# A change to a kernel

A Trainium2 kernel in Tile. Each change is traced through the code before it is run; then its result is given, and at the end why.

## The inputs

From the reference program:

~~~python
D_MODEL = 1024
BATCH = 1
SEQ = 4096
DEPTH = 1
D_MIX = D_MODEL
NORM_EPS = 1e-6
GLA_HEADS = 4
GLA_DK = 64
GLA_DV = 128
GLA_KW = GLA_HEADS * GLA_DK
GLA_VW = GLA_HEADS * GLA_DV
GLA_GATE_RANK = 16
GLA_TAU = 16.0
GLA_CHUNK = 64
RWKV_HEAD = 64
RWKV_W = D_MIX - GLA_VW
RWKV_HEADS = RWKV_W // RWKV_HEAD
RWKV_DECAY_RANK = 64
RWKV_A_RANK = 64
RWKV_GN_EPS = 64e-5
GLA_SPLITS = (GLA_KW, GLA_KW, GLA_VW, GLA_GATE_RANK, GLA_VW)
RWKV_SHIFT_SPLITS = (RWKV_W, RWKV_W, RWKV_W, RWKV_DECAY_RANK, RWKV_A_RANK)
GLA_IN = sum(GLA_SPLITS)
RWKV_SHIFT_W = sum(RWKV_SHIFT_SPLITS)
RWKV_IN = RWKV_SHIFT_W + RWKV_W
IN_WIDTH = GLA_IN + RWKV_IN
kernel_name = "hymba_gla_rwkv7_hybrid"
_drawn_inputs = setup_inputs
def setup_inputs(seed: int = 0) -> dict:
    key = jax.random.key(seed)
    ks = jax.random.split(key, 20)
    n = jax.random.normal
    L = DEPTH
    return {
        "x": n(ks[0], (BATCH, SEQ, D_MODEL), jnp.float32),
        "norm_w": 1.0 + 0.05 * n(ks[1], (L, D_MODEL), jnp.float32),
        "w_in": n(ks[2], (L, D_MODEL, IN_WIDTH), jnp.float32) * D_MODEL ** -0.5,
        "gla_gate_up": n(ks[3], (L, GLA_GATE_RANK, GLA_KW), jnp.float32) * GLA_GATE_RANK ** -0.5,
        "gla_gate_bias": 0.1 * n(ks[4], (L, GLA_KW), jnp.float32),
        "gla_norm_w": 1.0 + 0.05 * n(ks[5], (L, GLA_DV), jnp.float32),
        "rwkv_mu": jax.random.uniform(ks[6], (L, RWKV_SHIFT_W), jnp.float32),
        "rwkv_w0": jax.random.uniform(ks[7], (L, RWKV_W), jnp.float32, -6.0, -1.0),
        "rwkv_w_up": 0.1 * n(ks[8], (L, RWKV_DECAY_RANK, RWKV_W), jnp.float32),
        "rwkv_a0": 0.1 * n(ks[9], (L, RWKV_W), jnp.float32),
        "rwkv_a_up": 0.1 * n(ks[10], (L, RWKV_A_RANK, RWKV_W), jnp.float32),
        "rwkv_k_k": 0.85 + 0.05 * n(ks[11], (L, RWKV_W), jnp.float32),
        "rwkv_k_a": 1.0 + 0.05 * n(ks[12], (L, RWKV_W), jnp.float32),
        "rwkv_r_k": 0.1 * n(ks[13], (L, RWKV_HEADS, RWKV_HEAD), jnp.float32),
        "rwkv_ln_w": 1.0 + 0.05 * n(ks[14], (L, RWKV_W), jnp.float32),
        "rwkv_ln_b": 0.02 * n(ks[15], (L, RWKV_W), jnp.float32),
        "w_out": n(ks[16], (L, D_MIX, D_MODEL), jnp.float32) * D_MIX ** -0.5,
        "final_norm_w": 1.0 + 0.05 * n(ks[17], (D_MODEL,), jnp.float32),
    }
def setup_inputs(seed=0):
    import zlib
    import numpy as np
    out = dict(_drawn_inputs(seed))
    spreads = {}
    factors = {'gla_gate_bias': 3.511,
     'gla_norm_w': 2.685,
     'rwkv_w_up': 4.182,
     'rwkv_a0': 4.006,
     'rwkv_k_k': 3.057,
     'rwkv_k_a': 2.926,
     'rwkv_ln_w': 3.357,
     'rwkv_ln_b': 7.878}
    for name, (base, spread) in spreads.items():
        noise = np.random.default_rng([zlib.crc32(name.encode()), seed]).standard_normal(out[name].shape)
        drawn = base * np.exp(spread * noise) if base else spread * noise
        out[name] = __import__('jax').numpy.asarray(drawn.astype(out[name].dtype))
    for name, factor in factors.items():
        out[name] = (out[name] * factor).astype(out[name].dtype)
    return out
~~~

## The kernel

This version passes the check below. Parts that the changes do not touch are left out, as marked.

~~~python
import heapq
import math
from contextlib import ExitStack
import concourse.bass as bass
import concourse.tile as tile
from concourse import bass_isa, mybir
from concourse.masks import make_identity
from concourse._compat import with_exitstack
F32 = mybir.dt.float32
F16 = mybir.dt.float16
I32 = mybir.dt.int32
U8 = mybir.dt.uint8
# ... lines 13 to 15 left out
PSUM = bass.MemoryType.PSUM
DRAM = bass.MemoryType.DRAM
P = 128
DM = 1024
KT = 8
TB = 512
C = 64
# ... lines 23 to 32 left out
DO = 0.3
SO = 0.3
DL = 0.6
WO_ = 6.0
XN_ = 1
SN_ = 2
XL = 0.05
EL = 0.0
PB = {"ch": 1}
NBK = 7
NP_ = 12
KINDS = ((True, "dt.float32", 512), (False, "dt.float32", 512), (False, "dt.float16", 1024), (False, "dt.float16", 2048), (False, "dt.float32", 1024), (False, "dt.float32", 128))
OWN = ("EP", "ch", "x16")
NC = TB // C
DECAY = math.exp(-0.5)
GSC = 2.0 ** -19
W_WA = 0
W_R, W_RK, W_RV, W_RG = 1, 5, 9, 13
W_Q, W_K, W_V, W_GG = 17, 19, 21, 25
NWT = 29
PK_MU = 0
PK_W0 = 13
# ... lines 55 to 68 left out
CK_MC = 128
CK_MG = 256
CK_SM = 384
CK_GM = 896
CK_SEL = 1408
NCK = 1536
@with_exitstack
def hymba_kernel(ctx, tc, xT, wt, wg, wo, wua, gup, pk, ck, out):
# ... lines 77 to 80 left out
    one = ctx.enter_context(tc.tile_pool(name="one", bufs=1))
    wp = ctx.enter_context(tc.tile_pool(name="wp", bufs=1))
    big = ctx.enter_context(tc.tile_pool(name="big", bufs=1))
    un = ctx.enter_context(tc.tile_pool(name="un", bufs=1))
    rt = ctx.enter_context(tc.tile_pool(name="rt", bufs=1))
    dr = ctx.enter_context(tc.tile_pool(name="dr", bufs=1, space=DRAM))
    psp = ctx.enter_context(tc.tile_pool(name="psp", bufs=1, space=PSUM))
    TABLES = ("pkt", "scl", "invs", "hinv", "mu_s", "omu_s", "carry", "wosc", "woinv", "gnh")
# ... lines 89 to 92 left out
    def parts(ap):
        if ap.tensor.name == out.tensor.name or ap.tensor.name.rsplit("_", 1)[0] in TABLES:
# ... lines 95 to 99 left out
        if ap.tensor.name.rsplit("_", 1)[0][:-1] not in FINE:
# ... lines 101 to 121 left out
    class Array:
        def __init__(self):
            self.tile, self.form, self.f32, self.one, self.free, self.clock = {}, None, False, 0.0, 0.0, [0, 0.0, True]
        def put(self, t, d, cols, tiles):
            r, c, f32 = tiles
            form = (r[1] - r[0], c[1] - c[0])
            q = [(i, j) for i in range(r[0], r[1]) for j in range(c[0], c[1])]
            turn = form != self.form
            t = max([t, self.free] + [self.tile.get(k, 0.0) for k in (self.tile if turn else q)]) + 0.09 * turn
            w, k = int(t / 3.413), self.clock
            if w > k[0]:
                k[:] = [w, 0.0, w == k[0] + 1 and k[1] >= 3060]
            k[1] += cols
            d *= 1 if k[2] else 2
            full = len(q) == 16
            if full and f32 == 2:
# ... lines 138 to 146 stand in the diff
        rdy = lambda k: (lambda r: r[0] - 0.1 if r[1] == eng and eng in "VSG" else r[0])(ready.get(k, (0.0, "")))
        t = max([0.0] + [rdy(k) for a in ins for k in parts(a)]
                + [used.get(k, 0.0) for k in parts(out)]
                + [rdy(k) for k in parts(out) if eng != "T"])
        if eng == "T":
            t0, d = array.put(max(t, now[0]), d, cols, tiles)
            t, now[0] = t0, array.free
# ... lines 154 to 168 left out
    last, turn = [None, 0], [0]
    lease, leases, born, kinds, kind_of = {}, [], [], {}, {}
    def whole(ap):
        if ap.tensor.name == out.tensor.name:
            return []
        if ap.tensor.name.rsplit("_", 1)[0] in TABLES or ap.space == DRAM:
# ... lines 175 to 178 left out
    def lend(t):
        name = t.tensor.name
        if name not in kind_of:
            kind = (t.space == PSUM, str(t.dtype), math.prod(t.shape[1:]))
            if t.space == DRAM or kind not in KINDS or name.split("_")[0] in OWN:
# ... lines 184 to 190 left out
    class Step:
        def __init__(self, n, t0, eng, d, lag, cols, tiles, tab, f):
            self.n, self.t0, self.eng, self.d, self.lag, self.f = n, t0, eng, d, lag, f
            self.cols, self.tiles, self.tab, self.on, self.to, self.next = cols, tiles, tab, {}, [], None
            self.form = tiles and (tiles[0][1] - tiles[0][0], tiles[1][1] - tiles[1][0])
# ... lines 196 to 199 left out
    def put(t0, eng, d, lag, cols, tiles, tab, outs, ins, f):
        keys = lambda aps: {k: k in {y for x in aps for y in leased(x)} for a in aps for k in whole(a)}
        ki, ko = keys(ins), keys(outs)
        for k in list(ki) + list(ko):
# ... lines 204 to 233 left out
    def forward(rank, ahead=0.0):
        wait, can, free = {e: [] for e in "VSGTD"}, {e: [] for e in "VSGTD"}, dict.fromkeys("VSGTDH", 0.0)
        pes, tab, run = Array(), 0, None
        left, ready, start = [len(s.on) for s in steps], [0.0] * len(steps), [0.0] * len(steps)
        end = [0.0] * len(steps)
# ... lines 239 to 244 left out
        for _ in steps:
# ... lines 246 to 288 left out
    def backward(end):
        wait, can, free, form = {e: [] for e in "VSGTD"}, {e: [] for e in "VSGTD"}, dict.fromkeys("VSGTD", 0.0), None
        left, ready, late = [len(s.to) for s in steps], [0.0] * len(steps), [0.0] * len(steps)
        for s in steps:
            if not s.to:
                heapq.heappush(wait[s.eng], (0.0, s.n))
        soonest = lambda e: free[e] if can[e] else max(free[e], wait[e][0][0]) if wait[e] else 1e18
        for _ in steps:
            e = min("VSGTD", key=soonest)
            t = soonest(e)
            while wait[e] and wait[e][0][0] <= t:
                n = heapq.heappop(wait[e])[1]
                heapq.heappush(can[e], (-end[n], n))
            s = steps[heapq.heappop(can[e])[1]]
            hold = long = s.d
            if e == "T":
                hold, form = s.d * s.form[0] * s.form[1] / 16 + 0.09 * (s.form != form), s.form
            elif e == "D":
                hold, long = max(0.63, s.d), s.d + 1.28
            free[e], late[s.n] = t + hold, t + long
            for m, lat in s.on.items():
                ready[m.n] = max(ready[m.n], late[s.n] - m.d if lat is None or lat < 0 else late[s.n] + lat)
                left[m.n] -= 1
                if not left[m.n]:
                    heapq.heappush(wait[m.eng], (ready[m.n], m.n))
        return [-t for t in late]
# ... lines 315 to 329 left out
    home, was = [], {}
    def settle(start, end, slip=0.0):
# ... lines 332 to 337 left out
        at = {t.tensor.name: (kind, i) for kind, ts in kinds.items() for i, t in enumerate(ts)}
# ... lines 339 to 341 left out
        else:
# ... lines 343 to 346 left out
            for kind, ts in kinds.items():
                till, new = [{} for _ in ts], {}
                for b in sorted((b for b in live if home[b][0] == kind), key=begin):
                    late = lambda i: max(max(till[i].get(k, 0.0) - t for k, t in opens[b].items()), 0.0)
                    x, _, i = min((late(i), max(till[i].values(), default=0.0), i) for i in range(len(ts)))
# ... lines 352 to 401 left out
                        t0 = account("T", o, ins, d, lag, cols, tiles)
# ... lines 403 to 424 left out
    def after(*what):
        t = 0.0
        for x in what:
            if isinstance(x, tuple):
                r = ring.get((x[0], F32))
                for i in range(x[1] if r else 0):
                    y = r[1][(r[0] + i) % len(r[1])]
                    t = max([t] + [used.get(k, 0.0) for k in parts(y)])
            else:
                t = max([t] + [ready.get(k, (0.0, ""))[0] for k in parts(x)])
        return t + EL
    def spawn(gen, prio):
        streams.append([prio, 0.0, None, gen])
    def run():
        while streams:
            can = [s for s in streams if s[2] is None or s[2]()]
            go = [s for s in can if s[1] <= now[0]]
            if not go:
                now[0] = min(s[1] for s in can)
                continue
            s = min(go, key=lambda s: s[0]() if callable(s[0]) else s[0])
            turn[0] += 1
# ... lines 447 to 452 left out
    V, S, G, T, D = (Engine(n, e) for n, e in (("V", nc.vector), ("S", nc.scalar), ("G", nc.gpsimd), ("T", nc.tensor), ("D", nc.sync)))
    ring = {}
    def sb(pool, shape, dt, tag, bufs=1):
        key = (tag, dt)
        if key not in ring:
            ring[key] = [0, [pool.tile(shape, dt, tag=f"{tag}_{i}", name=f"{tag}_{i}") for i in range(bufs)]]
        r = ring[key]
        t = r[1][r[0] % len(r[1])]
        r[0] += 1
        return t if pool is one else lend(t)
    def tmp():
        return sb(rt, [P, TB], F32, "xr", NXR)
    f4 = lambda t: t.rearrange("p (c t) -> p c t", c=4)
    f3 = lambda t: t.rearrange("p (c t) -> p c t", c=NC)
    xp = [[sb(big, [P, 2, 2, TB], F16, f"x16_{i}_{k}") for k in range(KT // 2)] for i in range(2)]
    x16 = [[x[k // 2][:, k % 2] for k in range(KT)] for x in xp]
    mfree = {k: [lend(big.tile([P, TB], F32, tag=f"mg{k}{i}", name=f"mg{k}{i}")) for i in range(n)] for k, n in NM.items()}
    xfirst = (mfree["g"] + mfree["r"])[:KT]
    wot = lambda: sb(wp, [P, 2, KT, P], F16, "wo", NW["o"])
    gtwo = sb(one, [P, 64], F32, "gtwo")
    G.memset(gtwo, 0.0)
    G.memset(gtwo[:, 16:48], 1.0)
    gones = gtwo[:, 16:48]
    for k in range(KT):
        D.dma_start(xfirst[k], xT[P * k:P * k + P, 0:TB])
# ... lines 478 to 488 stand in the diff
        q = slice(32 * g, 32 * g + 32)
        D.dma_start(sel[q, g, :], ck[q, CK_SEL:CK_SEL + P:64])
    ident = sb(one, [P, P], F32, "ident")
    make_identity(nc, ident)
    uh = [sb(one, [P, 512], F16, f"uh{i}") for i in range(2)]
    ul = sb(one, [P, 512], F16, "ul")
    usc = sb(one, [P, 8], F32, "usc")
    guph = [sb(one, [P, 256], F16, f"gup{i}") for i in range(2)]
    gsc = sb(one, [P, 10], F32, "gsc")
    half_p = sb(one, [P, 12], F32, "half_p")
    V.tensor_scalar_mul(half_p, pkt[:, PK_W0:PK_W0 + 12], 0.5)
    hka = sb(one, [P, 8], F32, "hka")
    V.tensor_scalar_mul(hka[:, 0:4], pkt[:, PK_KA:PK_KA + 4], 0.5)
    V.tensor_scalar(hka[:, 4:8], pkt[:, PK_KA:PK_KA + 4], -0.5, 1.0, ALU.mult, ALU.add)
    omu = sb(one, [P, 13], F32, "omu")
    V.tensor_scalar(omu, pkt[:, PK_MU:PK_MU + 13], -1.0, 1.0, ALU.mult, ALU.add)
    mu_s = sb(one, [P, 13], F32, "mu_s")
    omu_s = sb(one, [P, 13], F32, "omu_s")
    invs = sb(one, [P, 32], F32, "invs")
    hinv = sb(one, [P, 32], F32, "hinv")
    carry = sb(one, [P, 13], F32, "carry")
    V.memset(carry, 0.0)
    gnh = sb(one, [P, 4], F32, "gnh")
    Sst = [sb(one, [P, 64], F32, f"Sst{p}") for p in range(4)]
    Gst = [sb(one, [P, P], F32, f"Gst{j}") for j in range(2)]
    for t in Sst + Gst:
        G.memset(t, 0.0)
# ... lines 516 to 522 stand in the diff
    for t in SC:
        G.memset(t, 0.0)
    def pow2(mx, s_out, i_out):
        b = sb(rt, [P, 4], F32, "pw", 4)
        V.tensor_scalar_max(b[:, 0:1], mx, 1e-30)
        V.tensor_scalar(b[:, 1:2].bitcast(I32), b[:, 0:1].bitcast(I32), 0x7F800000, None, ALU.bitwise_and)
        V.tensor_scalar(s_out.bitcast(I32), b[:, 1:2].bitcast(I32), -1.0, float(268 << 23), ALU.mult, ALU.add)
        V.tensor_scalar(i_out.bitcast(I32), b[:, 1:2].bitcast(I32), float(-(14 << 23)), None, ALU.add)
    def all_max(m, o, st):
        yield after(m)
        ps = yield from need(st)
        T.matmul(ps[:, 0:P], lhsT=m.broadcast_to((P, P)), rhs=ident, start=True, stop=True)
        V.tensor_reduce(o, ps[:, 0:P], op=ALU.max, axis=AX.X)
        rel(st)
# ... lines 537 to 547 left out
    wgs = sb(one, [P, 2, KT, 32], F16, "wgs")
    scl = sb(one, [P, 32], F32, "scl")
    wosc = sb(one, [P, KT], F32, "wosc")
    woinv = sb(one, [P, KT], F32, "woinv")
    nwx = sb(one, [P, 10], F32, "nwx")
    split_done, first, made, got = set(), {}, dict(r=0, g=0), dict(r=0, g=0)
    pair = lambda st: [sb(wp, [P, KT, P], F16, "w" + st, NW[st]) for _ in range(2)]
    def split(src, sc, h, l):
        S.activation(h, src, AF.Copy, scale=sc)
# ... lines 557 to 576 left out
    def split_w(n, i):
        raw, hl = raws[n % 4], hls[n % 2]
        junk = hl.rearrange("p a k t -> p (a k t)").bitcast(F32).rearrange("p (k t) -> p k t", k=KT)
        iv = invs[:, i:i + 1]
# ... lines 581 to 666 left out
    def pbank(tag):
        return sb(psp, [P, TB], F32, tag, PB[tag])
# ... lines 669 to 671 left out
    def rel(st):
        banks.extend(held.pop(st, []))
    def need(st, n=1):
        rel(st)
        while True:
            if len(banks) < n:
                yield lambda: len(banks) >= n
            banks.sort(key=bank_free)
            if len(banks) >= n and bank_free(banks[n - 1]) <= now[0]:
                break
            if len(banks) >= n:
                yield bank_free(banks[n - 1])
        held[st] = [lend(banks.pop(0)) for _ in range(n)]
        return held[st] if n > 1 else held[st][0]
# ... lines 686 to 755 left out
        S.activation(junk[l], WA[l], AF.Abs, accum_out=m[l, 0:1])
        S.activation(WA[h], WA[h], AF.Tanh)
        S.activation(X[0][h], WA[h], AF.Copy, scale=16384.0)
# ... lines 759 to 761 left out
        S.activation(X[1][l], WA[l], AF.Copy, scale=m[l, 2:3])
# ... lines 763 to 771 left out
    lo, hi = slice(0, 64), slice(64, 128)
    def rwkv_ab(u, p, b, xs, LR):
        W = Wt[u % NBUF].rearrange("p c (a t) -> p c a t", a=7)
        nb = Wt[u % NBUF][:, :, 192:320]
# ... lines 776 to 779 left out
        S.activation(rn, rk, AF.Square, scale=pkt[:, PK_KK + p:PK_KK + p + 1])
# ... lines 781 to 784 left out
        S.activation(E, pz, AF.Tanh, scale=LR[1][0], bias=half_p[:, p:p + 1])
        V.tensor_scalar(E, E, 0.5, 0.5, ALU.mult, ALU.add)
        V.tensor_tensor_scan(E, smask, E, 0.0, ALU.mult, ALU.add)
        EP = sb(rt, [P, NC, C + 1], F32, "EP", 1)
# ... lines 789 to 791 left out
        S.activation(E, E, AF.Exp, scale=DECAY)
        EM = f3(E)
        PC = sb(rt, [P, NC, 1], F32, "PC", 3)
        V.tensor_copy(PC, EP[:, :, C:C + 1])
        ta = tA("ta")
        S.activation(ta, pa, AF.Tanh, scale=LR[1][1], bias=half_p[:, 4 + p:5 + p])
# ... lines 798 to 812 left out
        for q_, ob, ok in ((lo, lo, hi), (hi, hi, lo)):
            V.tensor_tensor(bk[q_, :, ok], f3(kf)[q_], EM[q_], ALU.mult)
        V.scalar_tensor_tensor(r, r, pkt[:, PK_RK + p:PK_RK + p + 1], kf, ALU.mult, ALU.mult)
        for e, q_ in enumerate((lo, hi)):
            V.tensor_tensor(W[q_, :, e, :], f3(rn)[q_], EP[q_, :, 0:C], ALU.mult)
        for q_, ob, ok in ((lo, lo, hi), (hi, hi, lo)):
            V.scalar_tensor_tensor(bk[q_, :, ob], f3(ta)[q_], -0.5, EM[q_], ALU.mult, ALU.mult)
        yield after(bk, Wt[u % NBUF][:, :, 0:192])
        for c0 in range(0, NC, 4):
            pe, po = yield from need("r", 2)
            pe, po = f4(pe), f4(po)
# ... lines 824 to 827 left out
            cc = slice(c0, c0 + 4)
            for e, (qb, qk, ps) in enumerate(((lo, hi, pe), (hi, lo, po))):
                for q_, a_ in ((qb, slice(3 + e, 6 + e, 2)), (qk, slice(e, 6 + e, 5))):
                    V.copy_predicated(W[q_, cc, a_, :], mc[q_].rearrange("p c (a t) -> p c a t", a=2),
                                      ps[q_].rearrange("p c (a t) -> p c a t", a=2))
        rel("r")
        hot.pop()
        F = sb(rt, [P, 1024], F32, "f4", 1).rearrange("p (k t) -> p k t", k=32)
        nd = sb(dr, [4, NC, 32, 32], F32, "nd", 8)
        for q in range(4):
            D.dma_start(nd[q].rearrange("c j i -> j c i"), nb[32 * q:32 * q + 32, :, 32 * q:32 * q + 32])
# ... lines 839 to 842 left out
        G.memset(Tc, 0.0)
        for g in range(4):
            G.memset(Tc[32 * g:32 * g + 32].rearrange("p m i -> p (m i)")[:, g:256:36], 1.0)
        E = V if u == 4 * NB - 1 else G
        for j in range(31):
            m, w = j // 4 + 1, 31 - j
            E.tensor_tensor(tm[:, :m, :w], Tc[:, :m, j:j + 1].broadcast_to((P, m, w)),
                            F[:, j:j + 1, j + 1:].broadcast_to((P, m, w)), ALU.mult)
            E.tensor_tensor(Tc[:, :m, j + 1:], Tc[:, :m, j + 1:], tm[:, :m, :w], ALU.add)
# ... lines 852 to 854 left out
        for q in range(4):
            D.dma_start(nb[32 * q:32 * q + 32, :, 32 * q:32 * q + 32],
                              td[:, :, NC * q:NC * q + NC].rearrange("m g c i -> (m g) c i"))
        yield lambda: done["V"] >= u
        v = shift((yield from proj((yield from get_w(W_RV + p, "r")), xs, "r")), 8 + p, tA("v"))
        yield lambda: done["C"] >= u - 1
# ... lines 861 to 863 left out
        S.activation(tg, pg, AF.Tanh, scale=hinv[:, i:i + 1])
        V.scalar_tensor_tensor(tg, tg, 1.0, pg, ALU.add, ALU.mult)
        rel("r")
        yield after(r)
        pst = yield from need("r")
        stat_mm(pst, bones, r)
        brow = sb(rt, [P, P], F32, "nya")
        S.copy(brow, pst[:, 0:P])
# ... lines 872 to 874 left out
        rel("r")
        pt = yield from need("r", 2)
        for c in range(NC):
            T.transpose(f4(pt[c // 4])[:, c % 4, :], bk[:, c, :], ident)
            if c == 3:
                yield now[0]
        for i in range(2):
            S.copy(bk[:, 4 * i:4 * i + 4, :], f4(pt[i]))
        rel("r")
        units[u] = (W, nb, v, bk, PC, bv, tg)
        done["A"] += 1
    def rwkv_i(nb):
        Ta = sb(rt, [P, NC, 32], F32, "Ta", 1)
        Vs = sb(rt, [P, NC, 32], F32, "Vs", 1)
        yield after(nb)
        for q0 in (0, 64):
            V.transpose(Ta[q0:q0 + 32], nb[q0:q0 + 32, :, q0:q0 + 32])
        yield after(Ta)
        pl = (yield from need("i")).rearrange("p (a c t) -> p a c t", a=2, c=NC)
        for c in range(NC):
            for q0 in (0, 64):
                T.matmul(pl[q0 + 32:q0 + 64, 0, c, :], lhsT=nb[q0:q0 + 32, c, q0 + 32:q0 + 64], rhs=Ta[q0:q0 + 32, c, :],
                         start=True, stop=True)
        for q0 in (0, 64):
            V.tensor_copy(Vs[q0 + 32:q0 + 64], pl[q0 + 32:q0 + 64, 0])
        yield after(Vs)
        for c in range(NC):
            for q0 in (0, 64):
                T.matmul(pl[q0:q0 + 32, 1, c, :], lhsT=Vs[q0 + 32:q0 + 64, c, :], rhs=nb[q0 + 32:q0 + 64, c, q0 + 32:q0 + 64],
                         start=True, stop=True)
        for q0 in (0, 64):
            S.copy(nb[q0:q0 + 32, :, q0 + 32:q0 + 64], pl[q0:q0 + 32, 1])
        rel("i")
    def turned(u, state=None):
        yield lambda: u in units
        v = units[u][2]
        yield after(v)
        pv, *py = (yield from need("y", 2)) if state else [(yield from need("y"))]
        pv = pv.rearrange("p (c t) -> p c t", c=NC)
        sv = svs[u] = sb(un, [P, NC, 2, 64], F32, "sv", 2)
        for c in range(NC):
            t_ = slice(C * c, C * c + C)
            if state:
                state(py[0], c)
            T.matmul(pv[hi, c, :], lhsT=v[lo, t_], rhs=c64[lo, :], start=True, stop=True)
            T.matmul(pv[lo, c, :], lhsT=v[hi, t_], rhs=c64[hi, :], start=True, stop=True)
        S.copy(sv[hi, :, 0, :], pv[hi])
        S.copy(sv[lo, :, 1, :], pv[lo])
        done["V"] += 1
        return py
    def rwkv_c(u, p, b, mgt, st_):
        W, nb, _, bkt, PC, bv, tg = st_
        sv = svs.pop(u)
        yield after(nb, bkt, sv)
        st = Sst[p]
        S.copy(sv[lo, 0, 0, :], st[lo])
        V.tensor_copy(sv[hi, 0, 1, :], st[hi])
        S.copy(Ss[:, 0, :], st)
        dd = ((lo, 0), (hi, 1))
        for c in range(NC):
            pc = pbank("ch").rearrange("p (a t) -> p a t", a=8)
            T.matmul(pc[:, 0:2, :], lhsT=W[:, c, 0:2, :].rearrange("p a t -> p (a t)"), rhs=sv[:, c], start=True, stop=True)
            us = sb(rt, [P, 64], F32, "us", 2)
            for q_, e in dd:
                S.copy(us[q_], pc[q_, e, :])
            if c > 0:
                for q_, e in dd:
                    S.copy(Ss[q_, c, :], sv[q_, c, e, :])
            psd = sb(rt, [P, 64], F32, "psd", 2)
            yield after(us) + XL
            T.matmul(pc[:, 2, :], lhsT=nb[:, c, :], rhs=us, start=True, stop=True)
            for q_, e in dd:
                S.copy(sv[q_, c, e, :], pc[q_, 2, :])
            S.activation(psd, Ss[:, c, :], AF.Copy, scale=PC[:, c])
            yield after(sv) + XL
            T.matmul(pc[:, 4:6, :], lhsT=bkt[:, c, :], rhs=sv[:, c], start=True, stop=True)
            for q_, e in dd:
                dst = sv[q_, c + 1, e, :] if c < NC - 1 else st[q_]
                V.scalar_tensor_tensor(dst, pc[q_, 4 + e, :], PC[q_, c], psd[q_], ALU.mult, ALU.add)
            if c < NC - 1:
                yield after(sv, ("ch", 1)) + XL
        def state(py, c):
            for q_, e in dd:
                T.matmul(py[q_, C * c:C * c + C], lhsT=Ss[q_, c, :], rhs=W[q_, c, 2, :], start=c == 0, stop=False)
        if u + 1 < 4 * NB:
            py, = yield from turned(u + 1, state)
        else:
            py = yield from need("y")
            for c in range(NC):
                state(py, c)
        py = py.rearrange("p (c t) -> p c t", c=NC)
        for c in range(NC):
            for q_, e in dd:
                T.matmul(py[q_, c, :], lhsT=sv[:, c, e, :], rhs=W[:, c, 5 + e, :], start=False, stop=c == NC - 1)
        yield lambda: done["C"] == done["CC"]
        y = sb(rt, [P, TB], F32, "cy")
        rs = sb(rt, [P, TB], F32, "crs")
        S.copy(y, py.rearrange("p c t -> p (c t)"))
        rel("y")
# ... lines 974 to 976 left out
    def rwkv_d(p, b, mgt, y, rs, bv, tg):
        yield after(rs)
        pst = yield from need("d")
        stat_mm(pst, bones, rs)
        st = newton(pst[:, 0:P], 1.0 / 64, 64e-5, None, "c")
        if b == NB - 1 and p == 3:
            rs = yield from need("d")
            yield after(st)
            spread(st, rs, 2)
        else:
            rel("d")
            bcast(st, 2, rs, "c")
        V.tensor_tensor(y, y, rs, ALU.mult)
        rel("d")
        V.scalar_tensor_tensor(y, y, pkt[:, PK_LW + p:PK_LW + p + 1], bv, ALU.mult, ALU.add)
        i = W_RG + p
        V.tensor_scalar(y, y, pkt[:, PK_LB + p:PK_LB + p + 1], hinv[:, i:i + 1], ALU.add, ALU.mult)
# ... lines 994 to 997 left out
        done["C"] += 1
    def gla_lr(xs):
        if not done["SU"]:
            yield lambda: done["SU"]
        yield after(wgs, xs[KT - 1])
        pr = yield from need("G")
        for n, (a, c) in enumerate(((0, 0), (0, 1), (1, 0))):
            for k in range(2):
                for g in range(4):
                    T.matmul(pr[32 * g:32 * g + 32, :], lhsT=wgs[:, a, 2 * g + k, :], rhs=xs[2 * g + k][:, c, :],
# ... lines 1008 to 1011 left out
        S.activation(hm, pr, AF.Copy, scale=gsc[:, 9:10])
        V.scalar_tensor_tensor(glr, pr, GSC, hm, ALU.mult, ALU.subtract)
        rel("G")
        return glr
    gla = {}
    def gla_proj(j, b, xs):
        n = 2 * b + j
        tG = lambda tag, n=1: sb(rt, [P, TB], F32, tag, n)
        g = gla[n] = {}
# ... lines 1021 to 1032 stand in the diff
            w = yield from get_w(i)
            yield after(w[0])
            ps = f4((yield from need("g")))
            for t in range(4):
                for m_, (a, c) in enumerate(((0, 0), (0, 1), (1, 0))):
                    if t + m_ > 0:
                        yield after(w[a])
                    for k in range(KT):
                        count["g"] += 0.25
                        T.matmul(ps[:, t, :], lhsT=xs[k][:, c, P * t:P * t + P], rhs=w[a][:, k, :],
                                 start=(m_ == 0 and k == 0), stop=(m_ == 2 and k == KT - 1))
            S.activation(vt[:, :, P * m:P * m + P], ps, AF.Copy, scale=invs[:, i:i + 1])
        rel("g")
        done["GV"] += 1
        for e in range(2):
# ... lines 1048 to 1050 left out
            tg = g[e] = tG("gg", 2)
            S.activation(tg, pg, AF.Tanh, scale=hinv[:, i:i + 1])
            V.scalar_tensor_tensor(tg, tg, 1.0, pg, ALU.add, ALU.mult)
            rel("g")
            done["GG"] += 1
    def gla_pair(j, b, mgt, glr):
        n = 2 * b + j
        tG = lambda tag, n=1: sb(rt, [P, TB], F32, tag, n)
        gb = pkt[:, PK_GB + j:PK_GB + j + 1]
        yield after(glr)
        pz = yield from need("G")
        for i in range(2):
            T.matmul(pz, lhsT=guph[i][:, P * j:P * j + P], rhs=glr, start=i == 0, stop=i == 1)
        bc, ep = tG("gbc"), tG("gep")
        V.tensor_scalar(bc, pz, gsc[:, 5 + j:6 + j], 0.0, ALU.add, ALU.min)
        S.activation(ep, pz, AF.Abs, bias=gb, scale=gsc[:, 4:5])
        S.activation(ep, ep, AF.Exp, scale=-1.0)
# ... lines 1068 to 1132 stand in the diff
        rel("G")
        yield after(*rss)
        pst = yield from need("G")
        for e in range(2):
            stat_mm(pst, gtwo[:, 32 - 32 * e:64 - 32 * e], rss[e], e == 0, e == 1)
        st = newton(pst[:, 0:P], 1.0 / P, 1e-6, None, "g")
        d = sb(dr, [2, 4, P], F32, "bcdh", 8)
        D.dma_start(d.rearrange("h g t -> g h t"), st[0:P:16])
        for e in range(2):
            D.dma_start(rss[e], d[e:e + 1].rearrange("h g t -> h (g t)").broadcast_to((P, TB)))
        rel("G")
        for e in range(2):
            h, o = 2 * j + e, os_[e]
            yield lambda: len(mfree["g"]) > 0 and done["GG"] > 2 * n + e
            V.scalar_tensor_tensor(o, o, gnh[:, h:h + 1], rss[e], ALU.mult, ALU.mult)
# ... lines 1148 to 1153 left out
        S.activation(junk, mgt[k], AF.Abs, accum_out=mgt[KT][:, k:k + 1])
    def out_block(b, mgt):
        am = sb(rt, [P, 4], F32, "oam", 2)
        yield from absmax_scale(mgt[KT], am[:, 0:1], am[:, 1:2], "o")
        mh = x16[b % 2]
        for k in range(KT):
            S.activation(mh[k][:, 0, :], mgt[k], AF.Copy, scale=am[:, 0:1])
            V.scalar_tensor_tensor(mh[k][:, 1, :], mgt[k], am[:, 0:1], mh[k][:, 0, :], ALU.mult, ALU.subtract)
        acc = sb(rt, [P, TB], F32, "xacc")
        for n in range(KT):
# ... lines 1164 to 1169 left out
            V.scalar_tensor_tensor(mgt[n], ps, iv, xr, ALU.mult, ALU.add)
            rel("o")
            if n == 0:
                S.activation(acc, mgt[n], AF.Square)
            else:
                S.activation(xr, mgt[n], AF.Square)
                G.tensor_tensor(acc, acc, xr, ALU.add)
        yield after(acc)
        pst = yield from need("o")
# ... lines 1179 to 1181 left out
        rel("o")
# ... lines 1183 to 1187 left out
    def out_last(b, mgt):
# ... lines 1189 to 1212 left out
        for i in range(2):
# ... lines 1214 to 1222 left out
            for n in range(KT):
                ps = yield from need("o")
                for m, (a, c) in enumerate(((0, 0), (0, 1), (1, 0))):
                    T.matmul(ps, lhsT=ws[i][:, n, a, :], rhs=mh[k][:, c, :], start=m == 0, stop=m == 2)
                V.scalar_tensor_tensor(part[n], ps, iv[:, 1 + i, n:n + 1], part[n], ALU.mult, ALU.add)
# ... lines 1228 to 1230 left out
            for n in range(len(sq)):
                yield after(sq[n])
                stat_mm(pst, gones, sq[n], n == 0, n == KT - 1)
            rel("o")
        rs = newton(pst[:, 0:P], 1.0 / DM, 1e-6, None, "g")
        pb = yield from need("o")
        yield after(rs)
# ... lines 1238 to 1242 left out
    done = dict.fromkeys(("A", "C", "G", "GE", "GV", "GG", "GH", "I", "CC", "O", "X", "W", "SU", "N", "V"), 0)
# ... lines 1244 to 1248 left out
    def setup():
        D.dma_start(bones, ck[:, CK_BONES:CK_BONES + 32])
        raw = sb(rt, [P, 1024], F32, "f4", 1).rearrange("p (k t) -> p k t", k=KT)[:, :, 0:16]
        D.dma_start(raw, wg)
        iv = invs[:, NWT:NWT + 1]
# ... lines 1254 to 1261 left out
        V.tensor_reduce(gsc[:, 2:3], ident.rearrange("p (g t) -> p g t", t=32)[:, :, 0:16], op=ALU.add, axis=AX.XY)
        V.tensor_scalar(gsc[:, 9:10], gsc[:, 2:3], -GSC, GSC, ALU.mult, ALU.add)
# ... lines 1264 to 1267 left out
        V.tensor_scalar(gsc[:, 7:8].bitcast(I32), gsc[:, 4:5].bitcast(I32), -1.0, float(254 << 23), ALU.mult, ALU.add)
        V.tensor_scalar_mul(gsc[:, 5:7], pkt[:, PK_GB:PK_GB + 2], gsc[:, 7:8])
        for i, t in enumerate(("crs", "qi")):
            q = slice(64 * i, 64 * i + 64)
            ur = sb(rt, [P, TB], F32, t)
            for h in range(2):
                D.dma_start(ur[64 * h:64 * h + 64], wua[64 * i:64 * i + 64])
            yield from absmax_scale(ur, usc[:, 2 * i:2 * i + 1], usc[:, 2 * i + 1:2 * i + 2], "W")
            S.activation(uh[i], ur, AF.Copy, scale=usc[:, 2 * i:2 * i + 1])
            V.scalar_tensor_tensor(ul[q], ur[q], usc[q, 2 * i:2 * i + 1], uh[i][q], ALU.mult, ALU.subtract)
            V.tensor_scalar_mul(usc[:, 4 + i:5 + i], usc[:, 2 * i + 1:2 * i + 2], 0.5 / 16384 if i == 0 else 0.5)
        D.dma_start(c64, ck[:, CK_C64:CK_C64 + 64])
# ... lines 1280 to 1294 stand in the diff
            load_raw(n, o[n])
        for n, i in enumerate(o):
            if n == 0:
                yield lambda: done["N"] > 0
            if n == XN_:
                yield lambda: done["X"] > 0
# ... lines 1301 to 1310 left out
            yield max(after(hls[(n + WA_) % 2]), now[0] + (WB_ if i < NWT else WO_))
# ... lines 1312 to 1316 left out
    def stream_a():
        for b in range(NB):
            yield lambda: done["X"] > b
            xs = x16[b % 2]
# ... lines 1321 to 1337 left out
    def stream_p():
        for b in range(NB):
            yield lambda: done["X"] > b
            for j in range(2):
                yield lambda: done["GH"] >= 4 * b + 2 * j
                yield from gla_proj(j, b, x16[b % 2])
    def stream_g():
        for b in range(NB):
            yield lambda: done["X"] > b
            glr = yield from gla_lr(x16[b % 2])
            for j in range(2):
                yield from gla_pair(j, b, mgts[b], glr)
            done["G"] += 1
    def stream_o():
        for b in range(NB):
            if b < NB - 1:
                yield lambda: done["C"] >= 4 * b + 4 and done["G"] > b and done["X"] >= b + 2
                yield from out_block(b, mgts[b])
            else:
                yield lambda: done["C"] >= 4 * b + 2 and done["G"] > b and done["A"] == 4 * NB
                yield from out_last(b, mgts[b])
            done["O"] += 1
    with tc.manual_schedule(engines={getattr(mybir.EngineType, e) for e in ("PE", "DVE", "Activation", "Pool", "SP")}):
        late = {"r": lambda: 2.5 if hot else 10 + count["r"] / (17 * 24) - DL * (count["r"] >= 17 * 24 * (NB - 1)), "g": lambda: 10 + count["g"] / (12 * 24) + DP,
                "o": lambda: 10 + count["o"] // (8 * 24) + count["o"] % (8 * 24) / (8 * 24) * SO + DO}
        for prio, gen in ((0, stream_x()), (1, stream_w()), (2, stream_c()), (3, stream_i()), (4, stream_g()),
                          (late["r"], stream_a()), (late["o"], stream_o()), (late["g"], stream_p())):
            spawn(gen, prio)
        run()
        settle([s.n for s in steps], None)
        start, end = forward([s.t0 for s in steps])
# ... lines 1369 to 1375 stand in the diff
            for slip in (5.0, 0.0):
                home[:] = kept
# ... lines 1378 to 1384 stand in the diff
    import numpy as np
    f = lambda n: np.asarray(d[n])[0]
    x = np.asarray(d["x"])[0]
    w = f("w_in")
    RW = 1552
    cols = [np.r_[RW + 1536:RW + 1664]]
# ... lines 1391 to 1399 left out
    col = lambda a: np.asarray(a).reshape(-1, P).T
# ... lines 1401 to 1406 left out
    ck = np.zeros((P, NCK), np.float32)
    ck[:64, CK_BONES] = 1
    ck[64:, CK_BONES + 16] = 1
    ck[:, CK_GONES:CK_GONES + 32] = 1
    ck[:, CK_C64:CK_C64 + 64] = np.tile(np.eye(64) - 1.0 / 64, (2, 1))
    j, t = i[:, None] % 64, np.arange(64)[None]
    ck[:, CK_MC:CK_MC + 64] = t > j
    ck[:, CK_MC + 64:CK_MC + 128] = t >= j
    ck[:, CK_MG:CK_MG + 128] = i[None] >= i[:, None]
    ck[i % 32 == 0, CK_SEL:CK_SEL + 64] = 1
    ck[i % 32 == 16, CK_SEL + 64:CK_SEL + 128] = 1
    ck[:, CK_SM:CK_SM + TB] = np.arange(TB) % C != 0
    ck[:, CK_GM:CK_GM + TB] = np.arange(TB) % P != 0
    return {"xT": x.T, "wt": wt, "wg": wg, "wo": wo, "wua": wua, "gup": f("gla_gate_up"), "pk": pk, "ck": ck}
def kernel(**inputs):
# ... lines 1422 to 1438 left out
    return _np.ascontiguousarray(got.T)[None]
~~~

## The check

Each version is built for the chip and then run in the instruction-level simulator with its race detector on. The run must end, and the outputs must be finite and agree with the reference within bounds. A version can fail by a data race, a semaphore race, a deadlock, NaN or inf, wrong values, a read of memory that it has not written, or a refusal by the build. The simulator fills memory that was never written with NaN and refuses most reads of bytes that still belong to an earlier tile. Tile gives a tile its slot at its first write; tiles of one tag take their slots in the order in which the code first writes them, while other ready work may be reordered; a deadlock over slots is found when the kernel is built. The race detector takes semaphore waits and drains, with what follows from them, as order. Queue order serves between TensorE's matmuls and transposes, except in the row-tile case below; on another engine it does not order a compute instruction's write after an earlier compute instruction's read, whatever the distance. It also counts as data races, when nothing orders them, two engines on one PSUM bank and 32-partition quadrant, reads included; two matmuls from different row tiles of one tiling mode into one bank and quadrant; and two Pool instructions in which different Q7 cores both read or both write the same 16 partitions, the cores being counted from each operand's start partition. A wait on an engine's compute instruction covers its earlier compute instructions. Most reads of SBUF or PSUM bytes last written under another tensor's name are refused, padding included.

## Change 1, to the kernel above

~~~diff
--- before.py
+++ after.py
@@ -138,9 +138,9 @@
                 load = 0.107 * (c[1] - c[0]) / 4
                 d = max(0.0, load - self.one) + max(d / 2, load) + d / 2
             for k in q:
-                self.tile[k] = t + (d if full or not f32 or form == (2, 2) else 0.66 * d)
+                self.tile[k] = t + (d if full or not f32 or form in ((2, 2), (1, 1)) else 0.66 * d)
             self.form, self.f32, self.one = form, f32 > 0, d / max(f32, 1)
-            self.free = t + (d if full or turn and f32 else d / 2 if f32 and form not in ((4, 1), (2, 2)) else 0.014)
+            self.free = t + (d if full or turn and f32 else d / 2 if f32 and form not in ((4, 1), (2, 2), (1, 1)) else 0.014)
             return t, d
     array = Array()
     def account(eng, out, ins, d, lag, cols=0, tiles=None):
@@ -478,11 +478,9 @@
     pkt = sb(one, [P, NPK], F32, "pkt")
     D.dma_start(pkt, pk)
     mc = sb(one, [P, 4, P], U8, "mc")
-    mg = sb(one, [P, 4, P], U8, "mg")
     bones = sb(one, [P, 32], F32, "bones")
     c64 = sb(one, [P, 64], F32, "c64")
     smask = sb(one, [P, TB], U8, "smask")
-    gmask = sb(one, [P, TB], U8, "gmask")
     sel = sb(one, [P, 4, 2], F32, "sel")
     G.memset(sel, 0.0)
     for g in range(4):
@@ -516,7 +514,7 @@
     NBUF = 2
     Wt = [sb(un, [P, NC, 448], F32, f"W{i}") for i in range(NBUF)]
     Ss = sb(un, [P, NC, 64], F32, "Ss")
-    SC = [sb(un, [P, 4, P], F32, f"SC{i}") for i in range(2)]
+    SC = [sb(un, [P, 4, C], F32, f"SC{i}") for i in range(2)]
     for i in range(NBUF):
         for c in range(NC):
             (G if c % 2 else V).memset(Wt[i][:, c], 0.0)
@@ -1021,12 +1019,12 @@
         i = W_K + j
         pkk = yield from proj((yield from get_w(i)), xs)
         yield lambda: done["GE"] > n
-        ki = g["ki"] = f4(tG("ki"))
-        V.scalar_tensor_tensor(ki, f4(pkk), invs[:, i:i + 1], g["bc"], ALU.mult, ALU.mult)
+        ki = g["ki"] = tG("ki")
+        V.scalar_tensor_tensor(ki, pkk, invs[:, i:i + 1], g["bc"], ALU.mult, ALU.mult)
         i = W_Q + j
         pq = yield from proj((yield from get_w(i)), xs)
-        qi = g["qi"] = f4(tG("qi"))
-        V.scalar_tensor_tensor(qi, f4(pq), invs[:, i:i + 1], g["ep"], ALU.mult, ALU.mult)
+        qi = g["qi"] = tG("qi")
+        V.scalar_tensor_tensor(qi, pq, invs[:, i:i + 1], g["ep"], ALU.mult, ALU.mult)
         vt = g["vt"] = sb(un, [P, 4, 2 * P], F32, "vt", 1)
         for m in range(2):
             i = W_V + 2 * j + m
@@ -1068,65 +1066,58 @@
         S.activation(ep, ep, AF.Ln, bias=1.0)
         rel("G")
         V.scalar_tensor_tensor(bc, bc, gsc[:, 4:5], ep, ALU.mult, ALU.subtract)
-        V.tensor_tensor_scan(bc, gmask, bc, 0.0, ALU.mult, ALU.add)
-        bc, ep = f4(bc), f4(ep)
-        nm = sb(rt, [P, 4, 4], F32, "nm", 2)
-        mid = bc[:, :, 63:64].rearrange("p c o -> p (c o)")
-        V.tensor_scalar(nm[:, 0], mid, -1.0 / 16, None, ALU.mult)
-        V.tensor_scalar(nm[:, 1], mid, 1.0 / 16, None, ALU.mult)
-        S.activation(nm[:, 2], mid, AF.Exp, scale=1.0 / 16)
-        for c in range(4):
-            S.activation(ep[:, c], bc[:, c], AF.Exp, scale=1.0 / 16, bias=nm[:, 0, c:c + 1])
-            S.activation(bc[:, c], bc[:, c], AF.Exp, scale=-1.0 / 16, bias=nm[:, 1, c:c + 1])
-        V.tensor_copy(nm[:, 3], ep[:, :, P - 1:P].rearrange("p c o -> p (c o)"))
-        V.tensor_tensor(nm[:, 2, 1:4], nm[:, 2, 1:4], nm[:, 3, 0:3], ALU.mult)
+        V.tensor_tensor_scan(bc, smask, bc, 0.0, ALU.mult, ALU.add)
+        dec = sb(rt, [P, NC, 1], F32, "dec", 2)
+        S.activation(ep, bc, AF.Exp, scale=1.0 / 16)
+        S.activation(bc, bc, AF.Exp, scale=-1.0 / 16)
+        V.tensor_copy(dec, f3(ep)[:, :, C - 1:C])
         yield lambda: n in gla
         g = gla[n]
         g["bc"], g["ep"] = bc, ep
         done["GE"] += 1
         yield lambda: done["GV"] > n
         ki, qi, vt = g["ki"], g["qi"], g["vt"]
-        kt, sm = bc, ep
-        yield after(ki)
+        two = ((0, lo), (1, hi))
+        yield after(ki, ep)
+        V.tensor_tensor(f3(ep), f3(ki), dec.broadcast_to((P, NC, C)), ALU.mult)
+        yield after(ep)
         pt = f4((yield from need("G")))
         for c in range(4):
-            T.transpose(pt[:, c, :], ki[:, c, :], ident)
+            T.transpose(pt[:, c, :], f4(ep)[:, c, :], ident)
+        kt = f4(bc)
         S.copy(kt, pt)
         rel("G")
         yield after(kt, vt)
-        pd = f4((yield from need("G")))
+        pd = [f4(t) for t in (yield from need("G", 2))]
         for c in range(4):
-            for e in range(2):
-                q_ = slice(64 * e, 64 * e + 64)
-                T.matmul(pd[q_, c, :], lhsT=kt[:, c, q_], rhs=vt[:, c, P * e:P * e + P], start=True, stop=True)
+            for a, r_ in two:
+                for e, q_ in two:
+                    T.matmul(pd[a][q_, c, :], lhsT=kt[r_, c, 64 * e:64 * e + 64], rhs=vt[r_, c, P * e:P * e + P], start=True, stop=True)
         gs = Gst[j]
-        t = gs
-        for c in range(4):
-            S.activation(sm[:, c], t, AF.Copy, scale=nm[:, 2, c:c + 1])
-            o = sb(rt, [P, P], F32, "gt", 2)
-            V.scalar_tensor_tensor(o, t, nm[:, 2, c:c + 1], pd[:, c, :], ALU.mult, ALU.add)
-            t = o
-        S.activation(gs, t, AF.Copy, scale=nm[:, 3, 3:4])
-        two = [(e, slice(64 * e, 64 * e + 64)) for e in range(2)]
+        sm = sb(un, [P, NC, P], F32, "sm")
+        S.copy(sm[:, 0], gs)
+        for c in range(NC):
+            V.scalar_tensor_tensor(sm[:, c + 1] if c + 1 < NC else gs, sm[:, c], dec[:, c], pd[c % 2][:, c // 2, :], ALU.mult, ALU.add)
         rel("G")
         scs = SC
         yield after(qi, ki)
-        pp = [f4(t) for t in (yield from need("G", 2))]
-        for c in range(4):
+        pp = [f3(t) for t in (yield from need("G", 2))]
+        for c in range(NC):
             for e, q_ in two:
-                T.matmul(pp[e][:, c, :], lhsT=ki[q_, c, :], rhs=qi[q_, c, :], start=True, stop=True)
+                T.matmul(pp[e][two[c % 2][1], c // 2, :], lhsT=f3(ki)[q_, c, :], rhs=f3(qi)[q_, c, :], start=True, stop=True)
         for e in range(2):
-            V.copy_predicated(scs[e], mg, pp[e])
+            V.copy_predicated(scs[e], mc[:, :, 64:128], pp[e][:, 0:4])
         rel("G")
         yield after(*scs, sm, vt)
-        po = [f4(t) for t in (yield from need("G", 2))]
-        for e in range(2):
-            for c in range(4):
-                T.matmul(po[e][:, c, :], lhsT=vt[:, c, P * e:P * e + P], rhs=scs[e][:, c, :], start=c == 0, stop=False)
+        po = [f3(t) for t in (yield from need("G", 2))]
         for c in range(4):
+            for e, a in ((0, 0), (1, 1), (0, 1), (1, 0)):
+                r_ = two[a][1]
+                T.matmul(po[e][:, 2 * c + a, :], lhsT=vt[r_, c, P * e:P * e + P], rhs=scs[e][r_, c, :], start=c == 0 and e == a, stop=False)
+        for c in range(NC):
             for e, q_ in two:
-                T.matmul(po[e][:, c, :], lhsT=sm[q_, c, :], rhs=qi[q_, c, :], start=False, stop=c == 3)
-        os_, rss = [tG("go", 2) for _ in range(2)], [t.rearrange("p c t -> p (c t)") for t in (kt, ki)]
+                T.matmul(po[e][:, c, :], lhsT=sm[q_, c, :], rhs=f3(qi)[q_, c, :], start=False, stop=c == NC - 1)
+        os_, rss = [tG("go", 2) for _ in range(2)], [bc, ki]
         for e in range(2):
             S.copy(os_[e], po[e].rearrange("p c t -> p (c t)"))
             S.activation(rss[e], os_[e], AF.Square)
@@ -1280,15 +1271,13 @@
     units, svs, hot = {}, {}, []
     mgts = [[None] * KT + [sb(one, [P, KT], F32, f"mxs{b % 3}")] for b in range(NB)]
     def masks():
-        for m_, o_ in ((smask, CK_SM), (gmask, CK_GM)):
-            mt = tmp()
-            D.dma_start(mt, ck[:, o_:o_ + TB])
-            G.tensor_copy(m_, mt)
-        mtmp = tmp().rearrange("p (a i) -> p a i", a=4)[:, 0:2]
-        D.dma_start(mtmp, ck[:, CK_MC:CK_MC + 256].rearrange("p (m i) -> p m i", m=2))
+        mt = tmp()
+        D.dma_start(mt, ck[:, CK_SM:CK_SM + TB])
+        G.tensor_copy(smask, mt)
+        mt = tmp()
+        D.dma_start(mt[:, 0:P], ck[:, CK_MC:CK_MC + P])
         for i in range(4):
-            G.tensor_copy(mc[:, i, :], mtmp[:, 0, :])
-            G.tensor_copy(mg[:, i, :], mtmp[:, 1, :])
+            G.tensor_copy(mc[:, i, :], mt[:, 0:P])
     def stream_w():
         o = w_order()
         for n in range(4):
@@ -1369,7 +1358,7 @@
         best = None
         for _ in range(NP_):
             for i in range(2):
-                start, end = forward(backward(end), 0.7)
+                start, end = forward(backward(end), 0.7); print("IT",bool(home),round(max(end),1))
                 if best is None or max(end) < best[0]:
                     best = max(end), start, list(home)
             kept = list(home)
@@ -1378,7 +1367,7 @@
                 settle(start, end, slip)
                 if forward(start)[1]:
                     break
-        start, home[:] = best[1:]
+        print("MODEL",best[0]); start, home[:] = best[1:]
         for s in sorted(steps, key=lambda s: (start[s.n], s.n)):
             s.f()
 def _layout(d):
~~~

### Trace

1. The diff in order.
   - `Array.put`: two form tests gain `(1, 1)`. Host-side timing model only.
   - Tables: `mg` and `gmask` are dropped. `SC` goes from [P,4,128] to [P,4,64] F32.
   - `gla_proj`: `ki` and `qi` become flat [P,512] views.
   - `gla_pair`: the scan uses `smask`, tag `dec` [P,8,1] replaces `nm`, and the mid shift goes. `ep` is reused for `ki*dec`, `kt` lies in `bc`, `pd` becomes two banks, `sm` becomes its own tag [P,8,128] in `un`, and `gt` goes. Scores land on partition halves, and `po` is filled by 64-row matmuls.
   - `masks`: one load for `smask`, one of 128 columns for `mc`.
   - Two `print` calls at build time.

2. Timing model and prints. They alter only start estimates. `forward` still works from `s.on`, so the dependencies between steps remain. No effect on values.

3. Space. `sm` adds 4096 bytes. `SC` returns 2×1024, `mg` and `gmask` 512 each, `gt` 2×512 and `nm` 2×64, while `dec` adds 2×32. That is 4096 + 64 − 2048 − 1024 − 1024 − 128 = −64 bytes. Space does not grow before any padding.

4. Leases. `SC` at 256 elements is no longer in `KINDS`, so it stays in its own memory. `sm` at 1024 F32 matches a kind and can be lent like `vt`. All eight slots are written in each pair: slot 0 by `S.copy(sm[:, 0], gs)`, slots 1 to 7 by the loop at c = 0..6, and c = 7 writes `gs`. Nothing unwritten is read. The interior of `lend` and the `FINE` list are left out.

5. Masks. `CK_MC` holds `t > j` in 64 columns and `t >= j` in the next 64, with `j = i % 64`. So `mc[:, :, 64:128]` is `t >= j` on both halves, shape [P,4,64]. `pp[e][:, 0:4]` and `scs[e]` have that shape too. `SC` is zeroed by `G.memset(t, 0.0)`, so entries above the mask read as zero. `mt[:, 0:P]` is written by the DMA before the copies read it.

6. Arithmetic. The scan resets every 64 columns, `ep` = exp(b/16), `bc` = exp(−b/16), and `dec` is `ep` at column 63 of each chunk. The recurrence S' = dec·S + (k·dec)ᵀv matches `sm[:, c]*dec[:, c] + pd`. Does dropping the mid shift overflow? Log-sigmoid sums over 64 steps divided by 16 are a few units for these gates, so the exponentials stay far inside fp32.

7. Is `ep` overwritten before `qi` reads it? The overwrite follows `yield lambda: done["GV"] > n`, and `gla_proj` issues the `qi` product before raising `GV`. The write therefore comes later in traced order, and Tile generates the wait. `dec` is likewise copied out of `ep` first. Closed.

8. State matmuls. For c=0: a=0, e=0 writes `pd[0][0:64, 0]` from rows 0–63; e=1 writes `pd[0][64:128, 0]` from rows 0–63; a=1 writes `pd[1]` from rows 64–127. c=3 repeats this at slot 3. Bank `pd[a]` only ever sees row tile a. Chunk c is read from `pd[c % 2][:, c // 2]`, which agrees. No two row tiles meet in one bank.

9. Score matmuls. For e the operands lie at `q_` = 64e, and the output is `pp[e]`. c=0 goes to partitions 0–63 slot 0, c=1 to 64–127 slot 0, c=7 to 64–127 slot 3. Row tile e owns bank `pp[e]`, and every product is complete with `start=True`. Clean.

10. Output matmuls. The loop order is `((0, 0), (1, 1), (0, 1), (1, 0))`. The trips at c=0:
   - e=0, a=0: rows 0–63, output `po[0][:, 0, :]`, 128 partitions, start.
   - e=1, a=1: rows 64–127, output `po[1][:, 1, :]`, start.
   - e=0, a=1: rows 64–127, output `po[0][:, 1, :]`, no start.
   - e=1, a=0: rows 0–63, output `po[1][:, 0, :]`, no start.

   Each `lhsT=vt[r_, c, P * e:P * e + P]` has K=64 and M=128, so all four are one tiling mode (64 rows, all columns) with two row tiles. `po[0]` is one 2 KiB bank: 8×64 F32.

11. Does anything order the first and third trips? They write different columns of one bank, in all four quadrants, from row tiles 0 and 64. Their inputs `vt`, `scs` and `sm` are ready before the loop (`yield after(*scs, sm, vt)`), no other engine acts between them, and the yield itself emits no instruction. The second trip uses the same row tile as the third, but `po[1]`, so it gives no order against the first. The Trainium skill's PSUM page says different row tiles cannot access one bank at the same time and that software must synchronise them; such writes raise a collision error or give silently wrong sums. Tile gives two TensorE instructions queue order only, and the check does not accept queue order across row tiles of one tiling mode in one bank and quadrant.

12. Could the accumulation demand a wait? Start bits: the first trip clears bank `po[0]` and the third relies on that clear, so a dependency exists. It is TensorE to TensorE, though, and the printed code places no semaphore or drain there. The inside of `T.matmul` (lines 352 to 424) is left out; nothing printed shows it adding one.

13. The replaced code differs in kind. Its intra-chunk matmul took all 128 rows (`vt[:, c, ...]`), and the state matmul then used row tile e into `po[e]`, so one mode never put two row tiles into that bank. The new last loop adds more pairs: `sm[q_, c, :]` with e=0 uses rows 0–63 into `po[0]`, after the e=0, a=1 matmuls from rows 64–127 of the same mode. Middle trips c=1, 2 and the last trip c=3 repeat the conflict.

14. Remaining places. `rss = [bc, ki]` is overwritten by the squares after `kt` and `ki` were last read by TensorE, across engines where Tile supplies waits. `newton` and `stat_mm` take [P,512] as before. Operand shapes and partition starts are legal: `dec[:, c]` is [P,1], `po[e]` is [128,64] per slot.

15. Weighing. Values, masks, space and leases hold. The one fault is two row tiles of one tiling mode writing one PSUM bank and quadrant in `po[0]` and `po[1]`. It occurs in every pair and on any schedule, unless an unseen line adds a wait. The forecast is a data race reported on the first `gla_pair`.

Verdict before the run: it fails with a data race (chance of passing: 13 in 100).

### Result

The version failed with a data race.

~~~text
PsumBankConflict: PSUM bank conflict (core 0): PE WRITE(bank0_0_177) and the earlier PE WRITE(bank0_0_177) both use PSUM bank 0, partitions 0-31, and nothing orders them: the earlier instruction is PE instruction #1136 and engine PE is only synchronized with PE instructions through #1097. PSUM collision: two Tensor Engine matmuls from different row tiles (stationary operands at SBUF partitions 0 and 64, tiling mode 64x128) write the same PSUM bank quadrant (partitions 0-127 and 0-127) without ordering. The PE array runs different row tiles of one tiling mode concurrently; on trn2 this is NRT error 1004 (PSUM_COLLISION) at 4 or more fp32 columns per matmul and silently wrong sums at 1-2 columns.
Prior Instruction I-1654 :  PE Matmult wait:S[DVE_49]>=309 out=[dt.float32@bank0_0_177_set:[[512, 128], [1, 64]]] in=[dt.float32@SC0_0_131_set:[[256, 64], [1, 64]], dt.float32@sv_1_277_set:[[1024, 64], [1, 128]]] start_tensor_calc=True stop_tensor_calc=False tile_size=(64, 128) tile_position=(0, 0)  update:S[PE_49]++1
Current Instruction I-1668 :  PE Matmult out=[dt.float32@bank0_0_177_set+64:[[512, 128], [1, 64]]] in=[dt.float32@SC0_0_131_set+16384:[[256, 64], [1, 64]], dt.float32@sv_1_277_set+65536:[[1024, 64], [1, 128]]] start_tensor_calc=False stop_tensor_calc=False tile_size=(64, 128) tile_position=(64, 0) 
~~~

## Trying a fix

Steps 10 and 11 found it. The earlier write, #1136 at tile_position (0, 0), and the current one at (64, 0) are the e=0, a=0 and e=0, a=1 matmuls at c=0 into `po[0]`, here bank 0, at columns 0 and 64. PE is synchronized only through #1097.

~~~diff
--- before.py
+++ after.py
@@ -515,10 +515,7 @@
     Wt = [sb(un, [P, NC, 448], F32, f"W{i}") for i in range(NBUF)]
     Ss = sb(un, [P, NC, 64], F32, "Ss")
-    SC = [sb(un, [P, 4, C], F32, f"SC{i}") for i in range(2)]
     for i in range(NBUF):
         for c in range(NC):
             (G if c % 2 else V).memset(Wt[i][:, c], 0.0)
-    for t in SC:
-        G.memset(t, 0.0)
     def pow2(mx, s_out, i_out):
         b = sb(rt, [P, 4], F32, "pw", 4)
@@ -1100,5 +1097,7 @@
             V.scalar_tensor_tensor(sm[:, c + 1] if c + 1 < NC else gs, sm[:, c], dec[:, c], pd[c % 2][:, c // 2, :], ALU.mult, ALU.add)
         rel("G")
-        scs = SC
+        scs = [f4(ep), kt]
+        V.memset(ep, 0.0)
+        V.memset(bc, 0.0)
         yield after(qi, ki)
         pp = [f3(t) for t in (yield from need("G", 2))]
@@ -1107,12 +1106,13 @@
                 T.matmul(pp[e][two[c % 2][1], c // 2, :], lhsT=f3(ki)[q_, c, :], rhs=f3(qi)[q_, c, :], start=True, stop=True)
         for e in range(2):
-            V.copy_predicated(scs[e], mc[:, :, 64:128], pp[e][:, 0:4])
+            for a, r_ in two:
+                V.copy_predicated(scs[e][r_, :, C * a:C * a + C], mc[r_, :, 64:128], pp[e][r_, 0:4])
         rel("G")
         yield after(*scs, sm, vt)
         po = [f3(t) for t in (yield from need("G", 2))]
         for c in range(4):
-            for e, a in ((0, 0), (1, 1), (0, 1), (1, 0)):
-                r_ = two[a][1]
-                T.matmul(po[e][:, 2 * c + a, :], lhsT=vt[r_, c, P * e:P * e + P], rhs=scs[e][r_, c, :], start=c == 0 and e == a, stop=False)
+            for e in range(2):
+                T.matmul(po[e][:, 2 * c:2 * c + 2, :].rearrange("p a t -> p (a t)"), lhsT=vt[:, c, P * e:P * e + P],
+                         rhs=scs[e][:, c, :], start=c == 0, stop=False)
         for c in range(NC):
             for e, q_ in two:
~~~

Each intra-chunk product now takes all 128 rows with block-diagonal scores, so `po[e]` afterwards sees only row tile e, as in the passing kernel. The scores lie in `ep` and `bc`, free once the transposes and state products have read them, and every pair zeroes them first. Dropping `SC` returns 2048 bytes per partition. The risks are the longer leases of both buffers and a later fault that the stop at the first pair hid. Chance of passing: 81 in 100.

The patched version passed the check.

The run confirms that the patched lines close the reported race and that no second fault follows; the patched version was not run on a chip. It cures the fault: the 64-row writes left in each `po[e]` come from row tile e alone. "the longer leases of both buffers" is false for `bc`, which `rss` already kept in use. Given up are the 64-row intra-chunk products, the compact `SC`, and the earlier release of `ep`.

## Why change 1 failed

The deciding rule is in the check, the message and the Trainium skill's PSUM page: queue order does not separate different row tiles of one tiling mode. In the code before the change the intra-chunk matmul took all 128 rows, and the state matmuls that followed it wrote `po[e]` from row tile e alone. Change 1 split the intra-chunk matmul into 64-row products, so both row tiles write each `po[e]` in one tiling mode with no wait between them. The hazard is real on trn2: 64 columns is in the range where the message gives error 1004 (not run).

The trace in hindsight. Steps 10 and 11 decided it; their first and third trips are the reported pair. Step 11 wrongly counts `sm` among the inputs of those two trips: they read only `vt` and `scs`, and `sm` belongs to the last loop.

Step 2, "They alter only start estimates", is false: those estimates also set emission order through `sorted(steps, key=lambda s: (start[s.n], s.n))`.

Step 14, "`newton` and `stat_mm` take [P,512]", is false for `newton`: it gets `pst[:, 0:P]`, 128 columns.

Step 12 rested on the left-out body of `T.matmul`; the result settles that no wait was added between this pair. Step 6's range of exponents was an estimate.

Step 13's further pairs, `sm` rows 0–63 after `vt` rows 64–127 in `po[0]`, were not reported, since the report shows one pair. The patched version removes them as well, because its `vt` matmuls take all 128 rows.

To carry over. When a change splits a full 128-row accumulation into 64-row matmuls, list the row tile of every matmul that writes each PSUM bank. Wherever two row tiles of one tiling mode write the same bank and 32-partition quadrant, require a semaphore wait or a drain that orders the later write after the earlier one, give each row tile its own bank, or keep the product at 128 rows with zeros in the half that must not count.
